# A change to a kernel

A Trainium2 kernel in Tile. Each change is traced through the code before it is run; then its result is given, and at the end why.

## The inputs

From the reference program:

~~~python
D_MODEL = 1024
BATCH = 1
SEQ = 256
DEPTH = 1
N_META = 16
EPS = 1e-6
D_HY = 512
HY_GROUPS = 8
HY_SHORT = 3
HY_EMB = 33
HY_BANDS = (HY_EMB - 1) // 2
HY_FFN = 64
HY_TARGET = 1e-2
HY_DECAY_HI = 0.3
HY_DECAY_LO = 1.5
D_RG = 1024
RG_HEADS = 8
RG_HEAD_DIM = D_RG // RG_HEADS
RG_CONV = 4
RG_C = 8.0
PEER_HEADS = 8
N_KEYS = 128
N_EXPERTS = N_KEYS * N_KEYS
D_KEY = 256
D_HALF = D_KEY // 2
PEER_TOPK = 16
PEER_CHUNK = 16
D_IN = 3 * D_HY + 2 * D_RG + 2 * D_MODEL
DEPTH_2 = 2
N_A = DEPTH_2 // 2
N_B = DEPTH_2 - N_A
HEAD_DIM = 64
CHUNK = 128
N_SG = 12
SG_WIDTH = N_SG * HEAD_DIM
DIL_PAIRS = ((128, 1), (512, 4), (2048, 16))
HEADS_PER_DIL = 4
N_DIL_HEADS = HEADS_PER_DIL * len(DIL_PAIRS)
DIL_Q_WIDTH = N_DIL_HEADS * HEAD_DIM
DIL_OUT_WIDTH = HEADS_PER_DIL * HEAD_DIM
N_MEM = 256
MEM_HEADS = 4
MEM_WIDTH = MEM_HEADS * HEAD_DIM
N_EXPERTS_2 = 16
N_EXPERT_GROUPS = 4
EXPERTS_PER_GROUP = N_EXPERTS_2 // N_EXPERT_GROUPS
TOP_K = 2
D_EXPERT = 1024
MOE_BLOCK = 128
def setup_inputs(seed=0):
    out = dict(first_inputs(seed))
    for name, value in second_inputs(seed + 1).items():
        if name != "x":
            out[name + "_2"] = value
    return out
def setup_inputs(seed=0):
    import zlib
    import numpy as np
    out = dict(_drawn_inputs(seed))
    spreads = {}
    factors = {'rg_gate_b': 4.338, 'sg_ln_g_2': 8.0, 'sg_ln_b_2': 8.0, 'hy_freq': 2.734}
    for name, (base, spread) in spreads.items():
        noise = np.random.default_rng([zlib.crc32(name.encode()), seed]).standard_normal(out[name].shape)
        drawn = base * np.exp(spread * noise) if base else spread * noise
        out[name] = __import__('jax').numpy.asarray(drawn.astype(out[name].dtype))
    for name, factor in factors.items():
        out[name] = (out[name] * factor).astype(out[name].dtype)
    return out
~~~

## The kernel

This version passes the check below. Parts that the changes do not touch are left out, as marked.

~~~python
import math
from contextlib import ExitStack
import numpy as np
import concourse.bass as bass
import concourse.tile as tile
from concourse import mybir
F32 = mybir.dt.float32
F32R = mybir.dt.float32r
I32 = mybir.dt.int32
U32 = mybir.dt.uint32
AF = mybir.ActivationFunctionType
ALU = mybir.AluOpType
AX = mybir.AxisListType
PSUM = bass.MemoryType.PSUM
P = 128
D = 1024
T = 256
# ... lines 18 to 20 left out
EPS = 1e-6
# ... lines 22 to 26 left out
HL_A = 2
# ... lines 28 to 35 left out
SG = 768
NE = 16
# ... lines 38 to 40 left out
E = mybir.EngineType
ENGINES = {E.PE, E.Activation, E.DVE, E.Pool}
def tpool(tc, **kw):
    return tc.tile_pool(reuse_waits="tile", **kw)
# ... lines 45 to 85 left out
def prep(inp):
# ... lines 87 to 92 left out
    parts = [("g_mix", i["g_mix"]), ("b_gate", i["b_gate"]), ("hcw", i["hy_conv_w"]), ("hcb", i["hy_conv_b"]),
# ... lines 94 to 132 left out
    a["w_v"] = _chunks(i["w_v_shared_2"])
# ... lines 134 to 144 left out
class K:
    def __init__(self, tc, a, ctx):
        self.tc, self.nc, self.a = tc, tc.nc, a
# ... lines 148 to 154 stand in the diff
        nc.vector.memset(self.eps6, EPS)
        self.mhalf = self.cst.tile([P, 1], F32, name="mhalf")
# ... lines 157 to 159 left out
        self.xt = ctx.enter_context(tpool(tc, name="xt", bufs=1))
    def buffers(self, ctx, name, ring, hl):
        self.rings.append((ctx.enter_context(tpool(self.tc, name="ring" + name, bufs=ring)), ring))
# ... lines 163 to 169 stand in the diff
        self.le = c[:, 0:128]
        self.lt16 = c[:, 128:192].bitcast(mybir.dt.bfloat16)
# ... lines 172 to 184 left out
        self.st = [room[:, i].rearrange("p (a b) -> p a b", a=4) for i in range(2)]
# ... lines 186 to 190 left out
        self.ps = self.eps.enter_context(tpool(self.tc, name="ps", bufs=4, space=PSUM))
# ... lines 192 to 200 left out
    def load(self, ap, w=2048, parts=1):
        t = self.slot()
        v = t[:, :w] if parts == 1 else t.rearrange("p (k f) -> p k f", k=parts)
        self.nc.sync.dma_start(v, ap)
        return t
    def load_rows(self, *rows):
        t = self.slot()
        out = []
        for n, r in enumerate(rows):
            v = t[:, n * D:n * D + r.shape[0]]
            self.nc.sync.dma_start(v, bass.AP(tensor=r.tensor, offset=r.offset, ap=[[0, P], [1, r.shape[0]]]))
            out.append(v)
        return out
    def split(self, w, pieces=1, pool=None, share=0, lo=True):
        if pool is None:
            self.hturn += 1
            pool = self.next(self.hls, self.hturn - 1)
        hi = pool.tile([P, 2048], F32R, name="hi")
        rest, lo = lo, pool.tile([P, 2048], F32R, name="lo")
        n = 2048 // min(pieces, 2)
        for c in range(0, 2048, n):
            self.nc.scalar.activation(hi[:, c:c + n], w[:, c:c + n], AF.Copy)
        n = 2048 // pieces
        for c in range(0, 2048 if rest else 0, n):
            o = slice(c, c + n)
            self.rest(w[:, o], hi[:, o], lo[:, o], self.nc.gpsimd if c + n > 2048 - share else None)
        return hi, lo
# ... lines 228 to 242 stand in the diff
    def bank(self):
        return self.ps.tile([P, 512], F32, name="bank")
    def wide(self):
        return self.ps.tile([P, 1024], F32, name="wide", bufs=2)
    def rsqrt(self, pool, v, eps, scale=1.0, name="rstd", r=None):
        r = pool.tile([P, 1], F32, name=name) if r is None else r
        self.nc.gpsimd.tensor_scalar(r, v, scale, eps, op0=ALU.mult, op1=ALU.add)
        self.nc.gpsimd.tensor_tensor(out=r, in0=r, in1=self.mhalf, op=ALU.pow)
        return r
    def mm3(self, ps, lhs, rhs, start, stop):
        mm = self.nc.tensor.matmul
        mm(ps, lhs[0], rhs[0], start=start, stop=False)
        mm(ps, lhs[0], rhs[1], start=False, stop=False)
        mm(ps, lhs[1], rhs[0], start=False, stop=stop)
def mixing(k, X):
    tc, nc, a, ident = k.tc, k.nc, k.a, k.ident
    es = ExitStack()
    k.ps = es.enter_context(tpool(tc, name="ps", bufs=8, space=PSUM))
# ... lines 261 to 275 left out
    with tpool(tc, name="pf", bufs=1) as pf:
# ... lines 277 to 306 left out
        with tc.manual_schedule(engines=ENGINES):
            nc.vector.memset(h2[64:65, :], 1.0)
            nc.scalar.activation(h1[:, 0:1], k.ones[:64, 0:1], AF.Sin)
            p1 = k.bank()
# ... lines 311 to 382 left out
        ps = k.bank()
# ... lines 384 to 388 left out
        ps = proj(ct)
        nc.scalar.activation(out, ps, AF.Identity, bias=vec("hcb", ct), scale=vec("hcw", 12 + ct))
# ... lines 391 to 395 left out
        ps = proj(12 + ct)
# ... lines 397 to 407 left out
    pr = er.enter_context(tpool(tc, name="pr", bufs=2))
# ... lines 409 to 414 left out
        I = pr.tile([P, 4, L], F32, name="I")
# ... lines 416 to 479 left out
        ps = proj(20 + ct, NM)
        nc.scalar.activation(gel[:, ct, :], ps, AF.Gelu_apprx_tanh)
    for c in range(4):
        ps = k.bank()
# ... lines 484 to 506 left out
        ps = proj(28 + ct, NM)
# ... lines 508 to 517 left out
    for c2 in range(4):
        w = k.load_split(a["rg_out"][c2])
        for q in range(2):
# ... lines 521 to 527 left out
            nc.scalar.activation(mp[0][:, ct, :], sg[:, ct, :], AF.Copy)
            k.rest(sg[:, ct, :], mp[0][:, ct, :], mp[1][:, ct, :])
    ss = [k.cst.tile([P, 4], F32, name=f"ss{i}") for i in range(2)]
    for c2 in range(4):
        w = k.load_split(a["w_out"][c2])
        for i in range(2):
            ps = k.bank()
            for j in range(8):
                k.mm3(ps[:, :256], [x[:, j, i * P:(i + 1) * P] for x in mp], [x[:, j, :] for x in w], j == 0, j == 7)
            o = X[i][:, c2 * 256:(c2 + 1) * 256]
            nc.vector.tensor_add(o, o, ps[:, :256])
            nc.scalar.activation(sg[:, i * 4 + c2, :], o, AF.Square, accum_out=ss[i][:, c2:c2 + 1])
    es.close()
    return ss
def bcast_row(k, pool, ap, n, name, bufs=None):
# ... lines 543 to 550 stand in the diff
            for j in range(4):
                nc.tensor.transpose(ps[:, j * P:(j + 1) * P], src[i][:, (q * 4 + j) * P:(q * 4 + j + 1) * P], k.ident)
            p3 = ps.rearrange("p (j t) -> p j t", j=4)
# ... lines 554 to 560 stand in the diff
    BF = mybir.dt.bfloat16
    HK, HALF, NP = 8, 64, 64
    es = ExitStack()
    pp = es.enter_context(tpool(tc, name="pp", bufs=1))
    accp = es.enter_context(tpool(tc, name="acc", bufs=1, space=PSUM))
    k.ps = es.enter_context(tpool(tc, name="ps", bufs=4, space=PSUM))
    e1f, e2f, cs, gt = [[pp.tile([P, P], F32, name=f"{n}{i}") for i in range(2)] for n in ("e1f", "e2f", "cs", "gt")]
    xT = k.halves()
    with tpool(tc, name="pn", bufs=1, side="right") as pn:
        fill(pn)
        g_ffn = bcast_row(k, pn, a["g_ffn"], D, "g_ffn")
        xn = [pn.tile([P, D], F32, name=f"xn{i}") for i in range(2)]
# ... lines 573 to 583 left out
    acc = [[accp.tile([P, 512], F32, name=f"acc{i}{q}") for q in range(2)] for i in range(2)]
    def keys(w):
        ps = k.bank()
# ... lines 587 to 592 left out
    sm = es1.enter_context(tpool(tc, name="sm", bufs=2))
    kT = sm.tile([P, 16, P], F32, name="kT", bufs=1)
# ... lines 595 to 597 left out
    def query(h):
        w = k.load_split(a["wq"][h], 8, PC, SH0)
        qT = sm.tile([P, 2, T], F32, name="qT")
# ... lines 601 to 605 left out
        sc = []
        for i in range(2):
# ... lines 608 to 611 left out
            sc.append(sm.tile([P, 256], F32, name=f"sc{i}"))
# ... lines 613 to 618 left out
        V.match_replace(out=rep, in_to_replace=vals[:, 0:8], in_values=src, imm_value=-3.0e38)
# ... lines 620 to 630 left out
        V.tensor_tensor(out=cand, in0=tv[:, 0, :, None].to_broadcast([P, 16, 16]),
                        in1=tv[:, 1, None, :].to_broadcast([P, 16, 16]), op=ALU.add)
# ... lines 633 to 646 left out
    sc = {0: query(0)}
# ... lines 648 to 662 left out
        V.tensor_tensor(out=g3, in0=c3, in1=c3[:, :, 0:1].to_broadcast([P, HK, 16]), op=ALU.subtract)
        nc.scalar.activation(gt[i], gt[i], AF.Exp)
        V.tensor_reduce(out=l, in_=g3, axis=AX.X, op=ALU.add)
        V.reciprocal(l, l)
        V.tensor_tensor(out=g3, in0=g3, in1=l[:, :, None].to_broadcast([P, HK, 16]), op=ALU.mult)
    es1.close()
    po = es.enter_context(tpool(tc, name="po", bufs=2))
# ... lines 670 to 674 left out
    for src, dst in ((e1f, eT[0]), (e2f, eT[1]), (gt, gr)):
# ... lines 676 to 686 left out
        V.tensor_tensor(out=B, in0=irep, in1=eT[1][:, None, ts].to_broadcast([P, P, 8]), op=ALU.is_equal)
        Q = po.tile([P, HALF, 8], BF, name="Q")
        V.tensor_tensor(out=Q, in0=irep[:, b * HALF:(b + 1) * HALF], in1=eT[0][:, None, ts].to_broadcast([P, HALF, 8]),
                        op=ALU.is_equal)
# ... lines 691 to 693 left out
        ps = k.bank()
# ... lines 695 to 700 left out
        ps = gates(0, g)
        ts = slice(g * 8, g * 8 + 8)
        V.tensor_tensor(out=first[:, :2 * c, ts], in0=first[:, :2 * c, ts], in1=ps[:, :2 * c, :], op=ALU.mult)
# ... lines 704 to 715 left out
    def parts(src):
        hi = po.tile([P, 2, T], F32R, name="shi")
        lo = po.tile([P, 2, T], F32R, name="slo")
# ... lines 719 to 728 left out
    def values(c):
        return k.load_split(a["peer_v"][c * 256:(c + 1) * 256].rearrange("(m p) d -> p m d", p=P), 2)
# ... lines 731 to 738 left out
    for c in range(NP // 2 - 1):
        pn, wn = parts(first[:, 2 * c + 2:2 * c + 4]), values(c + 1)
        nc.scalar.activation(second[:, c], gates(1, c), AF.Copy)
        add(c, p, w)
        p, w = pn, wn
    c = NP // 2 - 1
    nc.scalar.activation(second[:, c], gates(1, c), AF.Copy)
    u = k.load_split(a["uT"][c + 1])
    for c in range(c, NP):
        if c + 1 < NP:
            ps = keys(u)
        if c + 2 < NP:
            u = k.load_split(a["uT"][c + 2])
        if c + 1 < NP:
            pn = weigh(ps, c + 1)
# ... lines 754 to 773 stand in the diff
    mv = [pool.tile([P, 2], F32, name=f"mv{i}") for i in range(2)]
    r = []
    for i in range(2):
        nc.vector.bn_aggr(mv[i], st[i])
        r.append(k.rsqrt(pool, mv[i][:, 1:2], LN_EPS, name=f"rstd{i}"))
    for i in range(2):
        for c in range(0, n, step):
            o = x[i][:, c:c + step]
            nc.vector.scalar_tensor_tensor(out=o, in0=o, scalar=mv[i][:, 0:1], in1=g_row[:, c:c + step],
                                           op0=ALU.subtract, op1=ALU.mult)
            nc.vector.scalar_tensor_tensor(out=out[i][:, c:c + step], in0=o, scalar=r[i], in1=b_row[:, c:c + step],
                                           op0=ALU.mult, op1=ALU.add)
def mem_kv(k, pool, layers):
    nc, a = k.nc, k.a
    memT = [x.rearrange("p (k c) -> p k c", k=8) for x in k.split(k.load(a["memT"]), pool=pool)]
    for layer, (mkT, mv) in enumerate(layers):
        w = k.load_split(a["wmk"][layer])
        for c in range(2):
            ps = k.bank()
            for j in range(8):
                k.mm3(ps[:, :256], [x[:, j, c * P:(c + 1) * P] for x in w], [x[:, j, :] for x in memT], j == 0, j == 7)
            nc.scalar.activation(mkT[:, c, :], ps[:, :256], AF.Copy)
        w = k.load_split(a["wmv"][layer])
        for c in range(2):
            ps = k.bank()
            for j in range(8):
                k.mm3(ps[:, :256], [x[:, j, c * P:(c + 1) * P] for x in memT], [x[:, j, :] for x in w], j == 0, j == 7)
            nc.scalar.activation(mv[:, c, :], ps[:, :256], AF.Copy)
class MemAttention:
# ... lines 803 to 809 stand in the diff
            c, o = h % 2, h // 2 * 64
            nc.tensor.matmul(ps[:, h, :], self.qmT[o:o + 64, c, i * P:(i + 1) * P], self.mkT[o:o + 64, c, :],
                             start=True, stop=True)
        m = pool.tile([P, 4], F32, name="mam", bufs=1)
        l = pool.tile([P, 4], F32, name="mal", bufs=1)
        nc.vector.tensor_reduce(out=m, in_=ps, axis=AX.X, op=ALU.max)
        nc.vector.tensor_scalar(m, m, -0.125, None, op0=ALU.mult)
        pr = pool.tile([P, 4, 256], F32, name="sc1")
# ... lines 818 to 829 stand in the diff
                nc.tensor.transpose(pt[:, h, m, :], pr[:, h, m * P:(m + 1) * P], k.ident)
# ... lines 831 to 836 stand in the diff
            for m in range(2):
                nc.tensor.matmul(po[o:o + 64, c * P:(c + 1) * P], self.mv[:, m, c * P + o:c * P + o + 64], pT[:, h, m, :],
                                 start=m == 0, stop=m == 1)
        po = po[:, :2 * P].rearrange("p (c t) -> p c t", c=2)
        o = (slice(None), slice(None), slice(i * P, (i + 1) * P))
        nc.scalar.activation(self.moT[0][o], po, AF.Copy)
        k.rest(po, self.moT[0][o], self.moT[1][o])
class Weights:
    def __init__(self, k, layer):
        self.k, self.layer = k, layer
        seq = []
        for e in range(NE + 1):
            for kind, ee, c in (("g", e, 0), ("u", e, 0), ("d", e - 1, 0), ("g", e, 1), ("d", e - 1, 1), ("u", e, 1)):
                if 0 <= ee < NE:
                    seq += [(kind, ee, c, r) for r in range(2)]
        late = [x for x in seq if x[0] == "d" and x[1] >= NE - 2]
        self.seq = [x for x in seq if x not in late] + late
        self.raw, self.parts, self.n = {}, {}, 0
    def load(self, n):
        while self.n <= min(n, len(self.seq) - 1):
            kind, e, c, r = self.seq[self.n]
            w = self.k.a[{"g": "w_gate", "u": "w_up", "d": "w_down"}[kind]]
            self.raw[self.n] = self.k.load(w[self.layer, e, r * 512:(r + 1) * 512, c * 512:(c + 1) * 512].rearrange(
                "(k p) f -> p k f", p=P), parts=4)
            self.n += 1
    def begin(self, n, pool=None):
        self.load(n)
        w = self.raw.pop(n)
        self.parts[n] = hi, lo = self.k.split(w, 2, pool, lo=False)
        def rest(eng=None, c0=0, c1=2048):
            self.k.rest(w[:, c0:c1], hi[:, c0:c1], lo[:, c0:c1], eng)
        return rest
    def prepare(self, n, pieces=1, share=0):
        if n < len(self.seq):
            self.load(n)
            self.parts[n] = self.k.split(self.raw.pop(n), pieces, share=share)
def router_rows(k, room, layer):
    nc = k.nc
    w2 = room[:, :256].rearrange("p (j s e) -> p j s e", j=8, s=2)
    for s in range(2):
        nc.gpsimd.tensor_tensor(out=w2[:, :, s], in0=k.wr, in1=k.gb[:, layer, :, s, None].to_broadcast([P, 8, NE]),
                                op=ALU.mult)
    both = room[:, 256:256 + 2 * NE]
    nc.vector.tensor_reduce(out=both, in_=w2.rearrange("p j s e -> p (s e) j"), axis=AX.X, op=ALU.add)
    ps = k.bank()[:, :2 * NE]
    nc.tensor.matmul(ps, k.ones, both, start=True, stop=True)
# ... lines 883 to 889 stand in the diff
    nb = n // P
    last = D // n - 1
    st = [pool.tile([P, D // 256, 6], F32, name=f"st{i}") for i in range(2)]
# ... lines 893 to 899 stand in the diff
    def add(ps, c, i):
        z = X[i][:, c * n:(c + 1) * n]
        V.scalar_tensor_tensor(out=z, in0=z, scalar=ALPHA, in1=ps[:, :n], op0=ALU.mult, op1=ALU.add)
        for q in range(n // 256):
            V.bn_stats(st[i][:, c * n // 256 + q, :], z[:, q * 256:(q + 1) * 256])
    def turn(c, *tiles):
        m = len(tiles)
        pt = k.wide() if m == 2 else k.bank()
        pt = pt[:, :nb * m * P].rearrange("p (j t) -> p j t", j=nb)
        for i in tiles:
            for q in range(nb):
                o = (i % m) * P
                nc.tensor.transpose(pt[:, q, o:o + P], X[i][:, c * n + q * P:c * n + (q + 1) * P], k.ident)
        j = c * nb
        nc.scalar.activation(zT[j // 4][:, j % 4:j % 4 + nb, tiles[0] * P:(tiles[-1] + 1) * P], pt, AF.Copy)
    def logits(i, c0, c1):
# ... lines 916 to 934 stand in the diff
                               op0=ALU.subtract, op1=ALU.mult)
    def second(i, c):
        o = X[i][:, c * 512:(c + 1) * 512]
        nc.scalar.activation(o, o, AF.Copy, scale=k.rstd[i])
# ... lines 939 to 941 left out
        V.scalar_tensor_tensor(out=o, in0=both[:, :NE], scalar=k.mv[i][:, 0:1], in1=raw[:, i], op0=ALU.mult, op1=ALU.subtract)
        V.scalar_tensor_tensor(out=o, in0=o, scalar=k.rstd[i], in1=both[:, NE:], op0=ALU.mult, op1=ALU.subtract)
# ... lines 944 to 953 stand in the diff
    product(pss[1], 1, w, slice(0, nk // 2))
    turn(last, 0)
    product(pss[1], 1, w, slice(nk // 2, nk))
    spread(0)
    first(0, 0)
    logits(0, 0, last)
    add(pss[1], last, 1)
    spread(1)
    turn(last, 1)
    logits(1, 0, last)
    logits(0, last, last + 1)
    logits(1, last, last + 1)
    for _ in range(3):
# ... lines 967 to 974 left out
    def rest():
        first(1, 1)
        return second(1, 1)
    return rest
def layer_a(k, X, xT, mkT, mv):
    tc, nc, a = k.tc, k.nc, k.a
    es = ExitStack()
    k.banks()
    p1 = es.enter_context(tpool(tc, name="la", bufs=1))
    sm = es.enter_context(tpool(tc, name="lasm", bufs=2))
    u = [p1.tile([P, SG], F32, name=f"u{i}") for i in range(2)]
    gv2 = p1.tile([P, 2, SG], F32, name="gv")
    gv = [gv2[:, i] for i in range(2)]
    st = [p1.tile([P, 3, 6], F32, name=f"gst{i}") for i in range(2)]
    qmT = p1.tile([P, 2, T], F32, name="qmT")
# ... lines 990 to 1003 stand in the diff
            for j in range(8):
                k.mm3(ps[:, :256], [x[:, j, i * P:(i + 1) * P] for x in xT], [x[:, j, :] for x in w], j == 0, j == 7)
            o = dst[i][:, q * 256:(q + 1) * 256]
# ... lines 1007 to 1026 stand in the diff
            nc.tensor.matmul(ps[:, g * P:(g + 1) * P], wT[:, q * 4 + g, :],
                             gv2[:, :, (q * 4 + g) * 64:(q * 4 + g + 1) * 64], start=True, stop=True)
        p4 = ps.rearrange("p (g i d) -> p g i d", g=4, i=2)
        for i in range(2):
            s = sm.tile([P, 4, 64], F32, name="s")
# ... lines 1032 to 1038 stand in the diff
            for j in range(2):
                nc.tensor.transpose(pt[:, (j * 2 + i) * P:(j * 2 + i + 1) * P],
                                    u[i][:, q * 256 + j * P:q * 256 + (j + 1) * P], k.ident)
        p3 = pt.rearrange("p (j t) -> p j t", j=2)
# ... lines 1043 to 1060 stand in the diff
    tc, nc, a = k.tc, k.nc, k.a
    es = ExitStack()
# ... lines 1063 to 1075 stand in the diff
    v = [p1.tile([P, SG], F32, name=f"v{i}") for i in range(2)]
    mixT = [p1.tile([P, 2, T], F32R, name=f"mixT{s}") for s in range(2)]
# ... lines 1078 to 1089 stand in the diff
        for g in range(3):
            slope = float(np.float32(2.0) ** np.float32(-8.0 * (g * 4 + hh + 1) / 12.0))
            nc.gpsimd.tensor_scalar(t[:, g, :], k.rel, -slope, None, op0=ALU.mult)
        nc.gpsimd.tensor_add(t, t, k.msk)
        bias[hh] = t
    def weights(hh):
        for i in range(2):
            nk = P * (i + 1)
            ps = k.wide().rearrange("p (g n) -> p g n", n=256)[:, :3, :nk]
            for g in range(3):
                c, o = (g * 4 + hh) // 2, (hh % 2) * 64
                nc.tensor.matmul(ps[:, g, :], qT[o:o + 64, c, i * P:(i + 1) * P], kT[o:o + 64, c, :nk],
                                 start=True, stop=True)
# ... lines 1103 to 1113 stand in the diff
    def turn(hh):
        pT[hh] = sm.tile([P, 9, P], F32, name="pT").rearrange("p (g m) t -> p g m t", g=3)
        for i in range(2):
            t = sc.pop((hh, i))
            pt = k.wide().rearrange("p (g n) -> p g n", n=256)[:, :3, :P * (i + 1)]
            for g in range(3):
                for m in range(i + 1):
                    nc.tensor.transpose(pt[:, g, m * P:(m + 1) * P], t[:, g, m * P:(m + 1) * P], k.ident)
            o = pT[hh][:, :, i:2 * i + 1, :].rearrange("p g m t -> p g (m t)")
            if i:
                nc.vector.tensor_copy(o, pt)
            else:
                nc.scalar.activation(o, pt, AF.Copy)
    def mix(hh):
        c, o = hh // 2, (hh % 2) * 64
        for i in range(2):
            n = 0
            for g in range(3):
                vc = (g * 4 + hh) * 64
                for m in range(i + 1):
                    nc.tensor.matmul(po[o:o + 64, c * T + i * P:c * T + (i + 1) * P], v[m][:, vc:vc + 64],
                                     pT[hh][:, g, i + m, :], start=n == 0, stop=n == 3 * (i + 1) - 1)
                    n += 1
# ... lines 1137 to 1177 stand in the diff
    nc = k.nc
    V = nc.vector
# ... lines 1180 to 1188 left out
    def bc(v, m):
        return v[:, :, None].to_broadcast([P, v.shape[1], m])
    def red(x, op):
        o = t(x.shape[1])
        V.tensor_reduce(out=o, in_=x, axis=AX.X, op=op)
# ... lines 1194 to 1196 left out
        V.tensor_tensor(out=o, in0=x, in1=y, op=op)
        return o
    def parts(i, c):
        x, hi, lo = (x[:, c * 512:(c + 1) * 512] for x in (X[i], *hp[i]))
# ... lines 1201 to 1203 left out
    pr, s = t(2, NE), t(2)
# ... lines 1205 to 1217 left out
    V.tensor_tensor(out=pr, in0=pr, in1=bc(s, NE), op=ALU.mult)
# ... lines 1219 to 1222 left out
        V.tensor_tensor(out=pairs[:, :, o:o + 4 - d], in0=s4[:, :, :4 - d], in1=s4[:, :, d:], op=ALU.add)
# ... lines 1224 to 1229 left out
    V.tensor_scalar(off, off, 1.0, 1e30, op0=ALU.subtract, op1=ALU.mult)
    sm = tt(s4, off.rearrange("p i g -> p (i g)")[:, :, None].to_broadcast([P, 8, 4]), ALU.add)
    sm = sm.rearrange("p (i g) c -> p i (g c)", i=2)
    top, rest = t(2, 8), t(2, NE)
# ... lines 1234 to 1237 left out
        V.match_replace(out=rest[:, i, :], in_to_replace=top[:, i, :], in_values=sm[:, i, :], imm_value=-3e38)
# ... lines 1239 to 1244 left out
    V.tensor_scalar(key, M, -1000.0, 1000.0, op0=ALU.mult, op1=ALU.add)
    V.tensor_tensor(out=key, in0=key, in1=pk[:, :2 * NE].rearrange("p (i e) -> p i e", i=2), op=ALU.add)
# ... lines 1247 to 1249 left out
    def finish():
        for f in late:
            f()
        V.tensor_reduce(out=most, in_=pn[:, :NE], axis=AX.X, op=ALU.max)
    def gates():
        pm = tt(pr, M, ALU.mult)
        s = red(pm, ALU.add)
        V.tensor_scalar(s, s, ALPHA, None, op0=ALU.mult)
# ... lines 1258 to 1264 stand in the diff
    gt = rt.tile([P, 2, NE], F32, name="gt")
    key = rt.tile([P, 2, NE], F32, name="key")
    most = rt.tile([P, 1], I32, name="most")
    st = k.st
# ... lines 1269 to 1288 stand in the diff
    def slots(e):
        for i in range(2):
            nc.gpsimd.tensor_scalar(Pm[i][e // 4][:, e % 4, :], k.iota, key[:, i, e:e + 1], None, op0=ALU.is_equal)
    xgp = es.enter_context(tpool(tc, name="xg", bufs=1))
    psm = es.enter_context(tpool(tc, name="psm", bufs=1, space=PSUM))
    def bank(n):
        return psm.tile([P, 512], F32, name=n)
    XG = [xgp.tile([P, 4, 8, 2, CAP], F32R, name="xg")]
    late = ExitStack()
# ... lines 1298 to 1301 left out
    def dispatch(q, j, name="pt"):
        ps = bank(name) if isinstance(name, str) else name
# ... lines 1304 to 1308 left out
        src = ps.rearrange("p (s e c) -> p e s c", s=2, e=4)
# ... lines 1310 to 1327 left out
    def multiply(n):
# ... lines 1329 to 1331 left out
        ps = psum[kind, e, c]
        hi, lo = parts.pop(n)
# ... lines 1334 to 1355 left out
    def turn(e):
        act = ACT.pop(e)
        pt = bank("pt")
        for j in range(8):
            nc.tensor.transpose(pt[:, j * 64:(j + 1) * 64], act[:, j * P:(j + 1) * P], k.ident[:64, :64])
        AT[e] = rows(e + 1)[:, 0] if e == NE - 1 else XG[2].tile([P, 8, 2, CAP], F32R, name="aT", bufs=1)
        p3 = pt.rearrange("p (j c) -> p j c", j=8)
        nc.scalar.activation(AT[e][:, :, 0, :], p3, AF.Copy)
        nc.vector.tensor_tensor(out=AT[e][:, :, 1, :], in0=p3, in1=AT[e][:, :, 0, :].bitcast(F32), op=ALU.subtract)
# ... lines 1365 to 1374 left out
        ps = psum.pop(("d", e, c))
# ... lines 1376 to 1383 left out
    def begin(i, c):
        nc.tensor.matmul(y[i][c], k.ident, X[i][:, c * 512:(c + 1) * 512], start=True, stop=False)
# ... lines 1386 to 1395 left out
    sm = es.enter_context(tpool(tc, name="msm", bufs=2))
# ... lines 1397 to 1400 left out
    for n, (kind, e, c, r) in enumerate(seq):
        multiply(n)
        if r:
# ... lines 1404 to 1416 left out
            else:
                later(n, down, e, c)
                later(n + 1 if n + 1 < len(seq) else n, combine, e, c)
        if e % 4 == 2 and e // 4 + 1 < NE // 4 and kind != "d":
            later(n, dispatch, e // 4 + 1, "gu".index(kind) * 2 + c * 4 + r)
        for f, args in todo.pop(n, []):
            f(*args)
        if n < 3:
            prepare(n + 4, 2 - n // 2)
        elif n == 3:
            early.close()
            pool = late.enter_context(tpool(tc, name="late", bufs=2, side="right"))
            XG += [pool.tile([P, XGB - 4, 8, 2, CAP], F32R, name="xg2", bufs=1), pool]
        else:
            m = n + 5 - len(seq)
            prepare(n + 3, *((1,), (2, 1024), (4, 1024))[max(m, 0)] if m < 3 else ())
# ... lines 1433 to 1444 stand in the diff
    es.close()
    overflow(k, layer, X, gt, key, most, y, stats)
    with tpool(tc, name="ln2", bufs=1) as sm, tpool(tc, name="tps", bufs=4, space=PSUM) as k.ps, \
            tc.manual_schedule(engines=ENGINES):
        nb = [sm.tile([P, 1], F32, name=f"nb{i}") for i in range(2)]
# ... lines 1450 to 1456 stand in the diff
    tc, nc, a = k.tc, k.nc, k.a
    n = nc.values_load(most[0:1, 0:1], min_val=0, max_val=T)
    with tc.If(n > OVC), ExitStack() as es:
        p1 = es.enter_context(tpool(tc, name="ov", bufs=1))
        k.ps = es.enter_context(tpool(tc, name="ovps", bufs=2, space=PSUM))
        xT = p1.tile([P, 8, T], F32, name="xT")
        transpose_rows(k, X, xT, None)
        gov = p1.tile([P, 2, NE], F32, name="gov")
        far = p1.tile([P, 2, NE], F32, name="far")
        nc.vector.scalar_tensor_tensor(out=gov, in0=key, scalar=float(OVC), in1=gt, op0=ALU.is_ge, op1=ALU.mult)
        nc.vector.tensor_scalar(far, key, 999.0, None, op0=ALU.is_lt)
        nc.vector.tensor_mul(gov, gov, far)
        act = [p1.tile([P, D], F32, name=f"act{i}") for i in range(2)]
        aT = p1.tile([P, 8, T], F32, name="aT")
        sg = p1.tile([P, 256], F32, name="sg")
        w = [p1.tile([P, 8, 256], F32, name=f"w{i}") for i in range(2)]
        with tc.For_i(0, NE, 1) as e:
            def quarter(name, c, dst):
                src = a[name][layer, bass.ds(e, 1), :, c * 256:(c + 1) * 256]
                nc.sync.dma_start(dst, src.rearrange("e (k p) f -> p (e k) f", p=P))
            def product(lhs, wt, i):
                ps = k.bank()[:, :256]
                for j in range(8):
                    nc.tensor.matmul(ps, lhs[:, j, i * P:(i + 1) * P], wt[:, j, :], start=j == 0, stop=j == 7)
                return ps
# ... lines 1482 to 1499 left out
def emit(tc, a, out):
    with ExitStack() as ctx:
        k = K(tc, a, ctx)
        nc = k.nc
        px = ctx.enter_context(tpool(tc, name="px", bufs=1))
        X = [px.tile([P, D], F32, name=f"X{i}") for i in range(2)]
        sums = mixing(k, X)
        pk = ctx.enter_context(tpool(tc, name="mkv", bufs=1))
        kv = [[pk.tile([P, 2, 256], F32, name=f"m{n}{i}") for n in "kv"] for i in range(2)]
        xT = []
# ... lines 1510 to 1516 stand in the diff
                V.tensor_scalar(nb[i], k.mv[i][:, 0:1], k.rstd[i], -1.0, op0=ALU.mult, op1=ALU.mult)
# ... lines 1518 to 1523 stand in the diff
                V.tensor_scalar(X[1][:, c * 512:(c + 1) * 512], y[1][c], k.mv[1][:, 0:1], k.rstd[1],
                                op0=ALU.subtract, op1=ALU.mult)
            for q in range(4):
# ... lines 1527 to 1535 left out
                o = (slice(None), slice(q * 2, q * 2 + 2))
                V.tensor_copy(hi[o], full)
# ... lines 1538 to 1545 left out
        def store(pool, y, nb, g, b):
# ... lines 1547 to 1561 left out
            second(0, 0)
            second(0, 1)
# ... lines 1564 to 1576 stand in the diff
    arrays = prep(inputs)
# ... lines 1578 to 1582 left out
    out = nc.dram_tensor("out", (T, D), F32, kind="ExternalOutput").ap()
# ... lines 1584 to 1586 left out
    return r.results[0]["out"].reshape(1, T, D)
~~~

## The check

Each version is built for the chip and then run in the instruction-level simulator with its race detector on. The run must end, and the outputs must be finite and agree with the reference within bounds. A version can fail by a data race, a semaphore race, a deadlock, NaN or inf, wrong values, a read of memory that it has not written, or a refusal by the build. The simulator fills memory that was never written with NaN and refuses most reads of bytes that still belong to an earlier tile. Tile gives a tile its slot at its first write; tiles of one tag take their slots in the order in which the code first writes them, while other ready work may be reordered; a deadlock over slots is found when the kernel is built.

## Change 1, to the kernel above

~~~diff
--- before.py
+++ after.py
@@ -148,7 +148,7 @@
         nc = self.nc
         self.cst = ctx.enter_context(tpool(tc, name="cst", bufs=1))
         self.rings, self.hls, self.turn, self.hturn = [], [], 0, 0
-        self.to_come, self.ready = [], []
+        self.queue, self.ready = [], []
         self.buffers(ctx, "a", RING_A, HL_A)
         self.ident = self.cst.tile([P, P], F32, name="ident")
         self.eps6 = self.cst.tile([P, 1], F32, name="eps6")
@@ -163,7 +163,9 @@
         self.hls.append((ctx.enter_context(tpool(self.tc, name="hl" + name, bufs=hl)), hl))
         self.turn = self.hturn = 0
     def grow(self, ctx):
+        n = self.hturn
         self.buffers(ctx, "b", RING_B, HL_B)
+        self.hturn = n % HL_A
         pool = ctx.enter_context(tpool(self.tc, name="pack", bufs=1))
         c = pool.tile([P, CST], F32, name="cpack")
         self.nc.scalar.dma_start(c, self.a["c_pack"])
@@ -228,15 +230,13 @@
     def rest(self, w, hi, lo, eng=None):
         (eng or self.nc.vector).tensor_tensor(out=lo, in0=w, in1=hi.bitcast(F32), op=ALU.subtract)
         return lo
-    def ahead(self, pieces=1, share=0, lo=True):
-        if not self.to_come:
-            return lambda: None
-        w = self.load(self.to_come.pop(0))
-        hi, lo = parts = self.split(w, pieces, share=share, lo=lo)
-        self.ready.append([x.rearrange("p (k c) -> p k c", k=8) for x in parts])
-        return lambda: self.rest(w, hi, lo, self.nc.gpsimd)
-    def take(self, ap, pieces=1):
-        return self.ready.pop(0) if self.ready else self.load_split(ap, pieces=pieces)
+    def chunk(self, ap, k=8, pieces=2, share=0):
+        return lambda: self.ready.append(self.load_split(ap, k, pieces, share))
+    def step(self, *args):
+        if self.queue:
+            self.queue.pop(0)(*args)
+    def take(self):
+        return self.ready.pop(0)
     def load_split(self, ap, k=8, pieces=1, share=0):
         hi, lo = self.split(self.load(ap, parts=k if len(ap.shape) > 2 else 1), pieces, share=share)
         return [x.rearrange("p (k c) -> p k c", k=k) for x in (hi, lo)]
@@ -543,8 +543,9 @@
     t = pool.tile([P, n], F32, name=name, **({"bufs": bufs} if bufs else {}))
     k.nc.scalar.dma_start(t, bass.AP(tensor=ap.tensor, offset=ap.offset, ap=[[0, P], [1, n]]))
     return t
-def transpose_rows(k, src, hi, lo, tiles=(0, 1)):
+def transpose_rows(k, src, hi, lo, tiles=(0, 1), now=True):
     nc = k.nc
+    rest = []
     for i in tiles:
         for q in range(2):
             ps = k.bank()
@@ -554,7 +555,10 @@
             o = (slice(None), slice(q * 4, q * 4 + 4), slice(i * P, (i + 1) * P))
             nc.scalar.activation(hi[o], p3, AF.Copy)
             if lo is not None:
-                k.rest(p3, hi[o], lo[o])
+                rest.append(lambda p3=p3, o=o: k.rest(p3, hi[o], lo[o]))
+                if now:
+                    rest.pop()()
+    return rest
 def peer(k, X, sums, fill, then):
     tc, nc, a = k.tc, k.nc, k.a
     V = nc.vector
@@ -754,20 +758,29 @@
         add(c, p, w)
         if c + 1 < NP:
             p, w = pn, values(c + 1)
+            if c + 2 == NP:
+                k.step()
     g_fin = bcast_row(k, po, a["g_final"], D, "g_fin", 1)
     half = [slice(c * 512, (c + 1) * 512) for c in range(2)]
-    for i in range(2):
-        ss = [pp.tile([P, 1], F32, name=f"fs{i}{c}") for c in range(2)]
-        for c, s in enumerate(half):
-            V.tensor_add(X[i][:, s], X[i][:, s], acc[i][c])
-            h = po.tile([P, 512], F32, name="h")
-            nc.scalar.activation(h, X[i][:, s], AF.Square, accum_out=ss[c])
-        nc.gpsimd.tensor_add(ss[0], ss[0], ss[1])
-        r = k.rsqrt(pp, ss[0], EPS, 1.0 / D, f"rf{i}")
-        for s in half:
-            V.scalar_tensor_tensor(out=X[i][:, s], in0=X[i][:, s], scalar=r, in1=g_fin[:, s],
-                                   op0=ALU.mult, op1=ALU.mult)
-        then(i)
+    with tc.manual_schedule(engines=ENGINES):
+        r = []
+        for i in range(2):
+            ss = [pp.tile([P, 1], F32, name=f"fs{i}{c}") for c in range(2)]
+            for c, s in enumerate(half):
+                V.tensor_add(X[i][:, s], X[i][:, s], acc[i][c])
+                h = po.tile([P, 512], F32, name="h")
+                nc.scalar.activation(h, X[i][:, s], AF.Square, accum_out=ss[c])
+            nc.gpsimd.tensor_add(ss[0], ss[0], ss[1])
+            r.append(k.rsqrt(pp, ss[0], EPS, 1.0 / D, f"rf{i}"))
+        rest = []
+        for i in range(2):
+            for s in half:
+                V.scalar_tensor_tensor(out=X[i][:, s], in0=X[i][:, s], scalar=r[i], in1=g_fin[:, s],
+                                       op0=ALU.mult, op1=ALU.mult)
+            rest += then(i)
+        for q in range(2):
+            for f in rest[q::2]:
+                f()
     es.close()
 def layer_norm_rows(k, pool, x, st, g_row, b_row, out, n=D, step=512):
     nc = k.nc
@@ -803,7 +816,7 @@
     def __init__(self, k, pool, qmT, mkT, mv, moT):
         self.k, self.pool, self.qmT, self.mkT, self.mv, self.moT = k, pool, qmT, mkT, mv, moT
         self.pr = {}
-    def weights(self, i):
+    def scores(self, i):
         k, nc, pool = self.k, self.k.nc, self.pool
         ps = k.wide().rearrange("p (h n) -> p h n", h=4)
         for h in range(4):
@@ -818,12 +831,14 @@
         for h in range(4):
             nc.scalar.activation(pr[:, h, :], ps[:, h, :], AF.Exp, bias=m[:, h:h + 1], scale=0.125,
                                  accum_out=l[:, h:h + 1])
-        nc.vector.reciprocal(l, l)
-        nc.gpsimd.tensor_tensor(out=pr, in0=pr, in1=l[:, :, None].to_broadcast([P, 4, 256]), op=ALU.mult)
-        self.pr[i] = pr
-    def mix(self, i):
+        self.pr[i] = pr, l
+    def norm(self, i):
+        pr, l = self.pr[i]
+        self.k.nc.vector.reciprocal(l, l)
+        self.k.nc.gpsimd.tensor_tensor(out=pr, in0=pr, in1=l[:, :, None].to_broadcast([P, 4, 256]), op=ALU.mult)
+    def turn(self, i):
         k, nc, pool = self.k, self.k.nc, self.pool
-        pr = self.pr.pop(i)
+        pr = self.pr[i][0]
         pt = k.wide().rearrange("p (h m t) -> p h m t", h=4, m=2)
         for h in range(4):
             for m in range(2):
@@ -831,6 +846,10 @@
         pT = pool.tile([P, 9, P], F32, name="pT")[:, :8].rearrange("p (h m) t -> p h m t", h=4)
         nc.scalar.activation(pT[:, 0:2], pt[:, 0:2], AF.Copy)
         nc.vector.tensor_copy(pT[:, 2:4], pt[:, 2:4])
+        self.pr[i] = pT
+    def mix(self, i):
+        k, nc = self.k, self.k.nc
+        pT = self.pr.pop(i)
         po = k.bank()
         for h in range(4):
             c, o = h % 2, h // 2 * 64
@@ -883,7 +902,7 @@
     both = room[:, 256 + 2 * NE:256 + 4 * NE]
     nc.scalar.activation(both, ps, AF.Copy)
     return w2, both
-def out_proj_ln(k, pool, sm, name, cat, nk, X, layer, router):
+def out_proj_ln(k, pool, sm, cat, nk, X, layer, router, hook=None):
     tc, nc, a = k.tc, k.nc, k.a
     V = nc.vector
     n = 2048 // nk
@@ -893,7 +912,7 @@
     zT = [sm.tile([P, 4, 256], F32, name="sc1") for i in range(2)]
     w2, both = router
     raw = k.wide().rearrange("p (i e) -> p i e", i=2)[:, :, :NE]
-    wt = k.moe = Weights(k, layer)
+    wt = k.moe
     def product(ps, i, w, part=slice(None)):
         for m, (j, parts) in list(enumerate(cat))[part]:
             k.mm3(ps[:, :n], [x[:, i * P:(i + 1) * P] for x in parts], [x[:, j, :] for x in w], m == 0, m == nk - 1)
@@ -916,19 +935,24 @@
         for j in range(c0 * nb, c1 * nb):
             nc.tensor.matmul(raw[:, i], zT[j // 4][:, j % 4, i * P:(i + 1) * P], w2[:, j, 0], start=j == 0, stop=j == 7)
     for c in range(last):
-        w = k.load_split(a[name][c], nk)
+        w = k.take()
         for i in range(2):
             ps = k.bank()
-            product(ps, i, w)
+            if c == i == 0 and hook:
+                product(ps, i, w, slice(0, 6))
+                hook()
+                product(ps, i, w, slice(6, nk))
+            else:
+                product(ps, i, w)
             add(ps, c, i)
+        k.step()
         if c:
             turn(c - 1, 0, 1)
-    w = k.load_split(a[name][last], nk)
+    w = k.take()
     g, b = k.load_rows(a["ln1_g"][layer], a["ln1_b"][layer])
     wt.load(8)
     warm = pool.tile([P, 1], F32, name="warm")
     nc.scalar.activation(warm, st[0][:, last - 1, 0:1], AF.Exp, scale=0.0)
-    wt.prepare(0, 2, 1024)
     def first(i, c):
         o = X[i][:, c * 512:(c + 1) * 512]
         V.scalar_tensor_tensor(out=o, in0=o, scalar=k.mv[i][:, 0:1], in1=g[:, c * 512:(c + 1) * 512],
@@ -944,10 +968,7 @@
     def spread(i):
         V.bn_aggr(k.mv[i], st[i])
         k.rsqrt(None, k.mv[i][:, 1:2], LN_EPS, r=k.rstd[i])
-    k.region = ExitStack()
-    k.region.enter_context(tc.manual_schedule(engines=ENGINES))
     pss = [k.bank() for i in range(2)]
-    wt.prepare(1, 2, 1024)
     product(pss[0], 0, w)
     turn(last - 1, 0, 1)
     add(pss[0], last, 0)
@@ -990,14 +1011,24 @@
     moT = [p1.tile([P, 2, T], F32R, name=f"moT{s}") for s in range(2)]
     mixT = [p1.tile([P, 6, T], F32R, name=f"mixT{s}") for s in range(2)]
     ma = MemAttention(k, sm, qmT, mkT, mv, moT)
-    w = k.load_split(a["w_in_a"][6], pieces=4)
+    k.region = ExitStack()
+    k.region.enter_context(tc.manual_schedule(engines=ENGINES))
+    for _ in range(2):
+        k.step()
+    sgw = k.load(a["sgwT"], 1536).rearrange("p (g n) -> p g n", n=P)
+    wT = p1.tile([P, 12, P], F32, name="wT")
+    sgb = p1.tile([P, 12], F32, name="sgb")
+    nc.scalar.dma_start(sgb, a["sg_bT"])
+    w = k.take()
+    ps = [k.bank() for c in range(2)]
+    for j in range(8):
+        for c in range(2):
+            k.mm3(ps[c][:, :T], [x[:, j, c * P:(c + 1) * P] for x in w], [x[:, j, :] for x in xT], j == 0, j == 7)
     for c in range(2):
-        ps = k.bank()
-        for j in range(8):
-            k.mm3(ps[:, :T], [x[:, j, c * P:(c + 1) * P] for x in w], [x[:, j, :] for x in xT], j == 0, j == 7)
-        nc.scalar.activation(qmT[:, c, :], ps[:, :T], AF.Copy)
+        nc.scalar.activation(qmT[:, c, :], ps[c][:, :T], AF.Copy)
+    k.step()
     def inner(c):
-        w = k.load_split(a["w_in_a"][c], pieces=2)
+        w = k.take()
         dst, q = (u, c) if c < 3 else (gv, c - 3)
         for i in range(2):
             ps = k.bank()
@@ -1007,20 +1038,7 @@
             nc.scalar.activation(o, ps[:, :256], AF.Gelu)
             if c >= 3:
                 nc.vector.bn_stats(st[i][:, q, :], o)
-    ma.weights(0)
-    ma.weights(1)
-    inner(3)
-    sgw = k.load(a["sgwT"], 1536).rearrange("p (g n) -> p g n", n=P)
-    wT = p1.tile([P, 12, P], F32, name="wT")
-    nc.gpsimd.tensor_tensor(out=wT, in0=sgw[:, :12, :], in1=k.le[:, None, :].to_broadcast([P, 12, P]), op=ALU.mult)
-    sgb = p1.tile([P, 12], F32, name="sgb")
-    nc.scalar.dma_start(sgb, a["sg_bT"])
-    inner(4)
-    ma.mix(0)
-    lg, lb = k.load_rows(a["sg_ln_g"], a["sg_ln_b"])
-    inner(5)
-    ma.mix(1)
-    layer_norm_rows(k, sm, gv, st, lg, lb, gv, SG, 256)
+        k.step()
     def spread(q):
         ps = k.bank()
         for g in range(4):
@@ -1032,7 +1050,7 @@
             nc.vector.tensor_tensor(out=s, in0=p4[:, :, i, :],
                                     in1=sgb[:, q * 4:q * 4 + 4, None].to_broadcast([P, 4, 64]), op=ALU.add)
             uu = u[i][:, q * 256:(q + 1) * 256]
-            nc.gpsimd.tensor_mul(uu, uu, s.rearrange("p g d -> p (g d)"))
+            (nc.vector if q == 2 else nc.gpsimd).tensor_mul(uu, uu, s.rearrange("p g d -> p (g d)"))
     def turn(q):
         pt = k.bank()
         for i in range(2):
@@ -1043,18 +1061,31 @@
         o = (slice(None), slice(q * 2, q * 2 + 2))
         nc.scalar.activation(mixT[0][o], p3, AF.Copy)
         k.rest(p3, mixT[0][o], mixT[1][o])
+    ma.scores(0)
+    inner(3)
+    ma.norm(0)
+    ma.scores(1)
+    lg, lb = k.load_rows(a["sg_ln_g"], a["sg_ln_b"])
+    inner(4)
+    ma.norm(1)
+    nc.gpsimd.tensor_tensor(out=wT, in0=sgw[:, :12, :], in1=k.le[:, None, :].to_broadcast([P, 12, P]), op=ALU.mult)
+    ma.turn(0)
+    inner(5)
+    ma.mix(0)
+    ma.turn(1)
+    layer_norm_rows(k, sm, gv, st, lg, lb, gv, SG, 256)
     inner(0)
+    ma.mix(1)
     spread(0)
     inner(1)
+    turn(0)
     spread(1)
-    turn(0)
+    router = router_rows(k, sm.tile([P, 9, P], F32, name="pT").rearrange("p a b -> p (a b)"), 0)
     inner(2)
-    router = router_rows(k, sm.tile([P, 9, P], F32, name="pT").rearrange("p a b -> p (a b)"), 0)
+    turn(1)
     spread(2)
-    turn(1)
-    turn(2)
     cat = [(6 + j, [x[:, j, :] for x in moT]) for j in range(2)] + [(j, [x[:, j, :] for x in mixT]) for j in range(6)]
-    rest = out_proj_ln(k, p1, sm, "w_out_a", cat, 8, X, 0, router)
+    rest = out_proj_ln(k, p1, sm, cat, 8, X, 0, router, lambda: turn(2))
     es.close()
     return rest
 def layer_b(k, X, xT, mkT, mv, rows):
@@ -1063,13 +1094,14 @@
     k.banks()
     p1 = es.enter_context(tpool(tc, name="lb", bufs=1))
     sm = es.enter_context(tpool(tc, name="lbsm", bufs=2))
-    def projT(name, c, dst, j0):
-        w = k.take(a[name][c], pieces=4 if j0 == 0 else 2)
+    def projT(dst, j0, outer=False):
+        w = k.take()
         ps = [k.bank() for q in range(2)]
-        for q, j in [(q, j) for j in range(8) for q in range(2)] if c == 3 else [(q, j) for q in range(2) for j in range(8)]:
+        for q, j in [(q, j) for j in range(8) for q in range(2)] if outer else [(q, j) for q in range(2) for j in range(8)]:
             k.mm3(ps[q][:, :T], [x[:, j, q * P:(q + 1) * P] for x in w], [x[:, j, :] for x in xT], j == 0, j == 7)
             if j == 7:
                 nc.scalar.activation(dst[:, j0 + q, :], ps[q][:, :T], AF.Copy)
+        k.step()
     qT = p1.tile([P, 6, T], F32, name="qT")
     kT = p1.tile([P, 6, T], F32, name="kT")
     qmT = sm.tile([P, 3, 256], F32, name="bias")
@@ -1078,12 +1110,13 @@
     moT = [p1.tile([P, 2, T], F32R, name=f"moT{s}") for s in range(2)]
     ma = MemAttention(k, sm, qmT, mkT, mv, moT)
     def values(c):
-        w = k.load_split(a["w_v"][c], pieces=2)
+        w = k.take()
         for i in range(2):
             ps = k.bank()
             for j in range(8):
                 k.mm3(ps[:, :256], [x[:, j, i * P:(i + 1) * P] for x in xT], [x[:, j, :] for x in w], j == 0, j == 7)
             nc.scalar.activation(v[i][:, c * 256:(c + 1) * 256], ps[:, :256], AF.Copy)
+        k.step()
     bias, sc, pT = {}, {}, {}
     def offsets(hh):
         t = sm.tile([P, 3, 256], F32, name="bias")
@@ -1103,11 +1136,18 @@
             t = sm.tile([P, 4 if i else 3, nk], F32, name=f"sc{i}")[:, :3]
             nc.vector.scalar_tensor_tensor(out=t, in0=ps, scalar=0.125, in1=bias[hh][:, :, P - i * P:],
                                            op0=ALU.mult, op1=ALU.add)
-            m = sm.tile([P, 1], F32, name="m")
-            l = sm.tile([P, 1], F32, name="l")
+            sc[hh, i] = t
+        for i in range(2):
+            t = sc[hh, i]
+            m = sm.tile([P, 1], F32, name=f"m{i}")
+            l = sm.tile([P, 1], F32, name=f"l{i}")
             nc.vector.tensor_reduce(out=m, in_=t, axis=AX.XY, op=ALU.max)
             nc.vector.tensor_scalar(m, m, -1.0, None, op0=ALU.mult)
             nc.scalar.activation(t, t, AF.Exp, bias=m, accum_out=l)
+            sc[hh, i] = t, l
+    def norm(hh):
+        for i in range(2):
+            t, l = sc[hh, i]
             nc.vector.reciprocal(l, l)
             nc.scalar.activation(t, t, AF.Copy, scale=l)
             sc[hh, i] = t
@@ -1137,41 +1177,51 @@
         if hh % 2:
             nc.scalar.activation(mixT[0][:, c, :], po[:, c * T:(c + 1) * T], AF.Copy)
             k.rest(po[:, c * T:(c + 1) * T], mixT[0][:, c, :], mixT[1][:, c, :])
-    projT("w_in_b", 3, qmT, 0)
-    ma.weights(0)
-    projT("w_k", 0, kT, 0)
-    ma.weights(1)
-    projT("w_in_b", 0, qT, 0)
+    k.region = ExitStack()
+    k.region.enter_context(tc.manual_schedule(engines=ENGINES))
+    projT(qmT, 0, True)
+    ma.scores(0)
+    projT(kT, 0)
+    ma.norm(0)
+    ma.scores(1)
+    projT(qT, 0)
+    ma.norm(1)
+    ma.turn(0)
+    projT(kT, 2)
     ma.mix(0)
+    ma.turn(1)
+    projT(qT, 2)
+    ma.mix(1)
     offsets(0)
-    projT("w_k", 1, kT, 2)
-    ma.mix(1)
-    projT("w_in_b", 1, qT, 2)
+    offsets(1)
     rows()
-    projT("w_k", 2, kT, 4)
-    projT("w_in_b", 2, qT, 4)
+    projT(kT, 4)
+    projT(qT, 4)
+    values(0)
     weights(0)
-    offsets(1)
     weights(1)
-    values(0)
+    norm(0)
+    norm(1)
+    offsets(2)
+    offsets(3)
+    values(1)
     turn(0)
-    offsets(2)
+    turn(1)
     weights(2)
-    values(1)
-    turn(1)
-    offsets(3)
     weights(3)
+    norm(2)
+    norm(3)
     values(2)
     router = router_rows(k, sm.tile([P, 3, 256], F32, name="bias").rearrange("p a b -> p (a b)"), 1)
     po = k.bank()
     mix(0)
+    mix(1)
     turn(2)
-    mix(1)
     turn(3)
     mix(2)
     mix(3)
     cat = [(2 + j, [x[:, j, :] for x in moT]) for j in range(2)] + [(j, [x[:, j, :] for x in mixT]) for j in range(2)]
-    rest = out_proj_ln(k, p1, sm, "w_out_b", cat, 4, X, 1, router)
+    rest = out_proj_ln(k, p1, sm, cat, 4, X, 1, router)
     es.close()
     return rest
 def route(k, pool, X, rest, prepare, hp, gt, key, most):
@@ -1258,7 +1308,7 @@
         V.reciprocal(s, s)
         V.tensor_tensor(out=gt, in0=pm, in1=bc(s, NE), op=ALU.mult)
     return finish, gates
-def moe(k, layer, X, rest, then):
+def moe(k, w, X, rest, then):
     tc, nc, a = k.tc, k.nc, k.a
     es0, es = ExitStack(), ExitStack()
     rt = es0.enter_context(tpool(tc, name="mrt", bufs=1))
@@ -1269,20 +1319,20 @@
     pm = es.enter_context(tpool(tc, name="mo", bufs=1))
     hp = k.halves((2, D))
     hp = [[x[:, i, :] for x in hp] for i in range(2)]
-    seq, parts, prepare = k.moe.seq, k.moe.parts, k.moe.prepare
+    layer, seq, parts, prepare = w.layer, w.seq, w.parts, w.prepare
     psum, todo = {}, {}
     def stats(i, c):
         for q in range(2):
             nc.vector.bn_stats(st[i][:, c * 2 + q, :], y[i][c][:, q * 256:(q + 1) * 256])
     early, rp = ExitStack(), ExitStack()
     ep = early.enter_context(tpool(tc, name="early", bufs=1, side="right"))
-    finish, gates_of = route(k, rp.enter_context(tpool(tc, name="rt", bufs=1, side="right")), X, rest, k.moe.begin, hp, gt, key, most)
+    finish, gates_of = route(k, rp.enter_context(tpool(tc, name="rt", bufs=1, side="right")), X, rest, w.begin, hp, gt, key, most)
     Pm = [[pm.tile([P, 4, CAP], F32R, name=f"Pm{i}{q}") for q in range(4)] for i in range(2)]
     for i in range(2):
         nc.vector.tensor_tensor(out=Pm[i][0], in0=k.iota[:, None, :].to_broadcast([P, 4, CAP]),
                                 in1=key[:, i, :4, None].to_broadcast([P, 4, CAP]), op=ALU.is_equal)
     finish()
-    lo3 = k.moe.begin(3, ep)
+    lo3 = w.begin(3, ep)
     k.eps.close()
     psy = es0.enter_context(tpool(tc, name="psy", bufs=1, space=PSUM))
     y = [[psy.tile([P, 512], F32, name=f"y{i}{c}") for c in range(2)] for i in range(2)]
@@ -1433,12 +1483,11 @@
         m = n + 2 - len(seq)
         if m >= 0:
             if m:
-                k.ahead(2, 1024)
+                k.step()
             for i in range(2):
                 stats(i, m)
             if m == 0:
-                k.ahead(2, 1024)
-    last = k.ahead(2, lo=False)
+                k.step()
     g, b = k.load_rows(a["ln2_g"][layer], a["ln2_b"][layer])
     k.region.close()
     late.close()
@@ -1450,7 +1499,6 @@
         for i in range(2):
             nc.vector.bn_aggr(k.mv[i], st[i])
             k.rsqrt(None, k.mv[i][:, 1:2], LN_EPS / ALPHA ** 2, r=k.rstd[i])
-        last()
         then(sm, y, nb, g, b)
     es0.close()
 def overflow(k, layer, X, gt, key, most, y, stats):
@@ -1510,7 +1558,7 @@
         def turn(i):
             if i == 0:
                 xT[:] = k.halves()
-            transpose_rows(k, X, *xT, tiles=(i,))
+            return transpose_rows(k, X, *xT, (i,), False)
         V = nc.vector
         def scaled(i, c, y, nb):
             if c == 0:
@@ -1518,6 +1566,7 @@
             nc.scalar.activation(X[i][:, c * 512:(c + 1) * 512], y[i][c], AF.Identity, bias=nb[i], scale=k.rstd[i])
         later = []
         def enter(pool, y, nb, g, b):
+            k.step()
             hi, lo = xT[:] = k.halves()
             for c in range(2):
                 scaled(0, c, y, nb)
@@ -1564,13 +1613,22 @@
             first(1, 1)
             second(1, 1)
             save(1, 0)
+        def plan(layer, name, inner):
+            k.moe = Weights(k, layer)
+            for n, (w, i) in enumerate(inner):
+                k.queue.append(k.chunk(a[w][i], share=2048 if n == 0 or n == 2 and layer else 1024 if n < 3 else 0))
+            k.queue += [k.chunk(w, 8 // (layer + 1), 2) for w in a[name]]
+            k.queue += [lambda n=n, m=k.moe: m.prepare(n, 2, 1024) for n in range(2)]
+        plan(0, "w_out_a", [("w_in_a", c) for c in (6, 3, 4, 5, 0, 1, 2)])
         peer(k, X, sums, lambda p: mem_kv(k, p, kv), turn)
         k.grow(ctx)
         rest = layer_a(k, X, xT, *kv[0])
-        k.to_come = [a["w_in_b"][3], a["w_k"][0], a["w_in_b"][0]]
-        moe(k, 0, X, rest, enter)
+        moe_a = k.moe
+        plan(1, "w_out_b", [("w_in_b", 3), ("w_k", 0), ("w_in_b", 0), ("w_k", 1), ("w_in_b", 1), ("w_k", 2), ("w_in_b", 2),
+                            ("w_v", 0), ("w_v", 1), ("w_v", 2)])
+        moe(k, moe_a, X, rest, enter)
         rest = layer_b(k, X, xT, *kv[1], *later)
-        moe(k, 1, X, rest, store)
+        moe(k, k.moe, X, rest, store)
 def kernel(**inputs):
     import concourse.bacc as _bacc
     from concourse.bass_utils import run_bass_kernel_spmd as _run
~~~

### Trace

1. The hunks in order.
- `K`: `to_come` becomes `queue`. `grow` keeps `hturn % HL_A`. `ahead` becomes `chunk`, `step` and `take`.
- `transpose_rows`: the lo subtractions can be returned as lambdas.
- `peer`: one `k.step()` and a manual-schedule tail.
- `MemAttention`: split into scores, norm, turn and mix (tags sc1, mam, mal, pT).
- `out_proj_ln`: takes ready chunks, adds a hook, and drops the region opening and both prepares.
- `layer_a`, `layer_b`: region opened at the start, order changed, tags m0/m1/l0/l1.
- `moe`: receives `w`. `emit`: `plan` builds the queue.

2. Does the queue for layer a balance? `plan(0, ...)` puts in 7 inner chunks, then those of `w_out_a`. There `n = 2048 // 8 = 256` and `last = 3`, so 4 chunks are needed, then 2 prepares: 13 items. Steps: 1 in `peer`, 2 at the start, 1 after qmT, 6 in `inner`, 3 in `out_proj_ln`: 13. Takes: 1 + 6 + 4 = 11. The first take finds 3 ready. The last follows 13 steps, the eleventh of which produced its chunk. The order 6,3,4,5,0,1,2 matches qmT, inner(3,4,5,0,1,2). No take meets an empty list.

3. Layer b: 10 inner chunks, 2 of `w_out_b` (`n = 512`, `last = 1`), 2 prepares: 14. Steps: two in the moe tail (m = 0 and 1), one in `enter`, 7 `projT`, 3 `values`, 1 in `out_proj_ln`: 14. The sequence qm, k0, q0, k1, q1, k2, q2, v0, v1, v2 matches the calls. In the second moe the queue is empty and `if self.queue` makes the steps do nothing.

4. Which `Weights` object does each user see? `plan(1)` replaces `k.moe` before the first moe runs. `moe_a = k.moe` is saved beforehand and passed as `w`; `layer, seq, parts, prepare = w.layer, ...` uses it. The prepare lambdas bind `m=k.moe` at plan time, and `out_proj_ln` binds `wt` before the replacement. Each layer keeps its own weights. `wt.load(8)` now follows prepares 0 and 1; `load` continues from `self.n`, so nothing is fetched twice.

5. `for w in a[name]` iterates an array view that was previously only indexed with `[c]`. The printed lines do not show how that object iterates; nothing contradicts the expected 4 and 2 chunks.

6. Does the chunk split during `peer` survive `grow`? It lives in pool `hla`, entered on `ctx`, so `es.close()` leaves it. At that time `values(63)` holds the other of the HL_A = 2 slots and the uT pairs have been read. After `grow` the pool choice resumes at `n % 2`. If n is odd, the next pair goes to `a` (the slot of `values(63)`) and the third probably to `b`. The printed split calls give 8 wq, 64 uT, 64 values, 4 memory weights, 4 `rg_out` and 4 `w_out`, all even, with the input-projection chunks presumably 5632/256 = 22; the added chunk then makes n odd. `next` and some calls are left out, so this is likely rather than proven.

7. The tail of `peer`: could deferred lo subtractions exhaust PSUM? Two tiles times two q make 4 banks, and `ps` has `bufs=4` beside 4 `acc` banks: 8 in all. `p3=p3, o=o` binds each lambda; `rest[q::2]` visits all four. No fifth bank is asked for before a release. The subtraction reads PSUM on VectorE, which is allowed, with one PSUM input.

8. Attention state in memory attention: mal and mam have one buffer. `norm(0)` precedes `scores(1)` in both layers, so l of tile 0 has its last reader issued before l is rewritten. `self.pr[i]` goes from (pr, l) to pT; `turn` reads `[0]`, `mix` pops pT. In layer a pT sees turn(0), mix(0), turn(1), mix(1), then the router tile: with 2 buffers every third first write follows a finished reader list.

9. Layer b tags. `bias` (2): qmT, offsets(0), offsets(1), both after `scores(1)`, the last reader of qmT; offsets(2) and (3) come after weights(0) and (1); the router tile after weights(2). `sc1` (2): ma.turn(0) and ma.turn(1) precede weights(0) and (1); turn(0) and turn(1) precede weights(2) and (3). `pT`: mix(0) and mix(1) now both precede turn(2). `l0`/`l1`: norm(0) precedes weights(2). No slot is requested ahead of its releasing reader in program order, so fixed engine order forms no cycle here. The extra m and l tiles are [P, 1], small growth.

10. The hook: is mixT read before it is written? `cat` begins with two moT entries, then mixT 0 to 5. `slice(0, 6)` covers moT and mixT 0..3, written by turn(0) and turn(1). The hook runs turn(2), which writes mixT 4 and 5, and `slice(6, nk)` reads them. The transposes land in a separate `bank` tile inside the open group. The Trainium skill's PSUM page confines a `first_mm` clear to the bank written, so the partial sum stays. The second row tile runs after the hook.

11. `(nc.vector if q == 2 else nc.gpsimd).tensor_mul` has SBUF operands only. Chunk shares of 2048 place the whole subtraction on GpSimd, from SBUF raw and hi; legal.

12. Ring: `sgw` is held from its load until the wT multiply, after chunks 4, 5, lg/lb and 6 have been loaded. If the ring held only 4 tiles, `sgw` would keep one of them until wT, wT would wait on norm(1), and norm(1)'s reciprocal on chunk 6's subtraction, so chunk 6 would need one of the other three. RING_A and RING_B are left out; `wt.load(8)` keeps raws 2 to 8 plus a row slot in flight, which suggests a ring larger than 4.

13. Regions: `layer_a` and `layer_b` open `k.region`, and moe closes it by `k.region.close()` once per layer; the one in `out_proj_ln` is gone, so none is left open.

14. Weighing: no fault is established. The riskiest new access is the chunk kept over `grow`, supported by `self.hturn = n % HL_A`; after it, the long-held `sgw` slot. Both bear on a slot deadlock and depend on omitted sizes. The forecast is that the version passes, with a deadlock as the main alternative.

Verdict before the run: it passes the check (chance of passing: 80 in 100).

### Result

The version passed the check.

## Why change 1 passed

A near version deadlocked:

~~~text
DeadlockException: Deadlock detected!
Tile w_19206 (needed by I-19207, InstDMACopy from kernel.py::206) is waiting for a slot of tag 'w' (without tag= or offset=, a tile's tag is its name) of pool 'ringb' (bufs=4); all of that tag's slots are held by w_18816, w_18819, w_18821, w_18823.
Tile w_18829 (needed by I-18830, InstDMACopy from kernel.py::206) is waiting for a slot of tag 'w' (without tag= or offset=, a tile's tag is its name) of pool 'ringa' (bufs=4); all of that tag's slots are held by w_18673, w_18808, w_18825, w_18827.
[cut]
~~~

From that version to this one:

~~~diff
--- before.py
+++ after.py
@@ -1207,4 +1207,5 @@
     values(1)
     turn(0)
+    turn(1)
     weights(2)
     weights(3)
@@ -1212,10 +1213,9 @@
     norm(3)
     values(2)
-    turn(1)
     router = router_rows(k, sm.tile([P, 3, 256], F32, name="bias").rearrange("p a b -> p (a b)"), 1)
     po = k.bank()
     mix(0)
+    mix(1)
     turn(2)
-    mix(1)
     turn(3)
     mix(2)
~~~

The tightest place is layer b's run of head steps, now inside `manual_schedule`, where each listed engine keeps its written order. `sm` has `bufs=2`, so `weights(0)` and `weights(1)` fill both slots of `sc0` and of `sc1`. `weights(2)` needs those that `turn(0)` reads last, and `weights(3)` those that `turn(1)` reads last. This version writes `turn(1)` before `weights(2)`, so its transposes precede both claims.

The near version wrote `turn(1)` after `values(2)`. There the VectorE `scalar_tensor_tensor` of `weights(3)` waits for the head 1 tiles, while the two `wide` tiles (`bufs=2`) filled by `weights(3)` are read by that instruction and by the one for its second row tile, which stands behind it on VectorE. `turn(1)`, which would free the head 1 tiles, asks for a `wide` slot itself, and its transposes come later. That is a cycle.

The part of the message that is shown lists only the `w` rings, `ringa` and `ringb`. These are likely downstream: with VectorE stopped, splits do not finish and raw weights stay held. The cut hides whether `sc0` or `sc1` is named. The rule comes from the code: two buffers per tag, fixed order. `mix(1)` reads no `sc0` or `sc1` tile, and moving it is not needed for the `pT` slot that it frees, since in the near order it already preceded `turn(3)` (not run alone).

On a chip. No chip run of this version is shown, and a pass in the simulator leaves that open.

The trace in hindsight. Step 9 decided it: "turn(0) and turn(1) precede weights(2) and (3)" is the order that the near version broke. It names `sc1`; `sc0` follows the same rule.

Step 14 picks the wrong spot: "The riskiest new access is the chunk kept over `grow`". The evidence shown points to the place of `turn(1)` before `weights(3)`.

Step 12's "suggests a ring larger than 4" holds only for the two rings together: the message gives `ringa` and `ringb` 4 slots each, 8 together, which fits raws 2 to 8 plus a row slot. The pass settles its `sgw` doubt, step 5's iteration and step 6's survival over `grow` for this build. Steps 5, 6 and 12 rested on left-out lines. The counts of steps 2 and 3 (13 and 11; 14) recount correctly.

To carry over. When code under a fixed engine order is rearranged, list for each two-buffer tag the last reader of the tile two claims back, and check that it is written before the new claim and needs no PSUM slot which the claiming step still holds.
